# A change to a kernel

A Trainium2 kernel in raw Bass. Each change is traced through the code before it is run; then its result is given, and at the end why.

## The inputs

From the reference program:

~~~python
D_MODEL = 1024
BATCH = 1
SEQ = 1024
DEPTH = 1
DEC_BATCH = 1
DEC_SEQ = 64
PAST_LEN = 2048
CHUNK = 64
Q_BLOCK = 128
MIX_WIDTH = D_MODEL
DIFF_WIDTH = MIX_WIDTH // 2
SB_WIDTH = MIX_WIDTH - DIFF_WIDTH
DIFF_HEADS = 4
DIFF_QK_DIM = 64
DIFF_V_DIM = DIFF_WIDTH // DIFF_HEADS
DIFF_QK_WIDTH = DIFF_HEADS * 2 * DIFF_QK_DIM
SB_HEADS = 8
SB_HEAD_DIM = SB_WIDTH // SB_HEADS
IN_WIDTH = 2 * DIFF_QK_WIDTH + DIFF_WIDTH + 3 * SB_WIDTH
D_FF = -(-8 * D_MODEL // (3 * 256)) * 256
RMS_EPS = 1e-6
NEG_INF = -1e30
kernel_name = 'hymba_diff_stickbreak_stream_step'
_drawn_inputs = setup_inputs
def setup_inputs(seed: int = 0) -> dict:
    key = jax.random.key(seed)
    ks = jax.random.split(key, 20)
    f32 = jnp.float32
    nrm = lambda k, shape, scale: jax.random.normal(k, shape, f32) * scale
    return {
        'x_prompt': nrm(ks[0], (BATCH, SEQ, D_MODEL), 1.0),
        'x_sample': nrm(ks[1], (DEC_BATCH, DEC_SEQ, D_MODEL), 1.0),
        'cache_diff_k': nrm(ks[2], (DEPTH, DEC_BATCH, PAST_LEN, DIFF_HEADS, 2 * DIFF_QK_DIM), 1.0),
        'cache_diff_v': nrm(ks[3], (DEPTH, DEC_BATCH, PAST_LEN, DIFF_HEADS, DIFF_V_DIM), 1.0),
        'cache_sb_k': nrm(ks[4], (DEPTH, DEC_BATCH, PAST_LEN, SB_HEADS, SB_HEAD_DIM), 1.0),
        'cache_sb_v': nrm(ks[5], (DEPTH, DEC_BATCH, PAST_LEN, SB_HEADS, SB_HEAD_DIM), 1.0),
        'norm_attn_g': 1.0 + nrm(ks[6], (DEPTH, D_MODEL), 0.02),
        'w_in': nrm(ks[7], (DEPTH, D_MODEL, IN_WIDTH), D_MODEL ** -0.5),
        'lambda_q1': nrm(ks[8], (DEPTH, DIFF_QK_DIM), 0.1),
        'lambda_k1': nrm(ks[9], (DEPTH, DIFF_QK_DIM), 0.1),
        'lambda_q2': nrm(ks[10], (DEPTH, DIFF_QK_DIM), 0.1),
        'lambda_k2': nrm(ks[11], (DEPTH, DIFF_QK_DIM), 0.1),
        'diff_subln_g': 1.0 + nrm(ks[12], (DEPTH, DIFF_V_DIM), 0.02),
        'w_out': nrm(ks[13], (DEPTH, MIX_WIDTH, D_MODEL), MIX_WIDTH ** -0.5),
        'norm_ffn_g': 1.0 + nrm(ks[14], (DEPTH, D_MODEL), 0.02),
        'w_gate': nrm(ks[15], (DEPTH, D_MODEL, D_FF), D_MODEL ** -0.5),
        'w_up': nrm(ks[16], (DEPTH, D_MODEL, D_FF), D_MODEL ** -0.5),
        'w_down': nrm(ks[17], (DEPTH, D_FF, D_MODEL), D_FF ** -0.5),
        'norm_final_g': 1.0 + nrm(ks[18], (D_MODEL,), 0.02),
    }
def setup_inputs(seed=0):
    import zlib
    import numpy as np
    out = dict(_drawn_inputs(seed))
    spreads = {}
    factors = {'norm_attn_g': 2.734,
     'lambda_k1': 8.0,
     'lambda_q2': 8.0,
     'diff_subln_g': 6.046,
     'norm_ffn_g': 4.566,
     'norm_final_g': 8.402,
     'cache_diff_k': 8.0,
     'cache_diff_v': 8.0}
    for name, (base, spread) in spreads.items():
        noise = np.random.default_rng([zlib.crc32(name.encode()), seed]).standard_normal(out[name].shape)
        drawn = base * np.exp(spread * noise) if base else spread * noise
        out[name] = __import__('jax').numpy.asarray(drawn.astype(out[name].dtype))
    for name, factor in factors.items():
        out[name] = (out[name] * factor).astype(out[name].dtype)
    return out
~~~

## The kernel

This version passes the check below. Parts that the changes do not touch are left out, as marked.

~~~python
import itertools
import math
from contextlib import ExitStack
import concourse.bass as bass
from concourse import mybir
F32 = mybir.dt.float32
F32R = mybir.dt.float32r
ALU = mybir.AluOpType
ACT = mybir.ActivationFunctionType
AX = mybir.AxisListType
P = 128
CHUNK = 64
# ... lines 13 to 15 left out
BANK = 512
# ... lines 17 to 19 left out
    t0, n = tiles[i]
    return prompt[t0:t0 + n, :] if i < len(tiles) - 1 else sample[0:n, :]
def norm_rows_act(nc, act, src, junk, sumsq, done, count):
    if count:
        act.wait_ge(done, count)
    nc.scalar.activation(junk, src, ACT.Square, accum_out=sumsq).then_inc(done, 1)
# ... lines 26 to 30 left out
    tiles = token_tiles(t["seq"], t["dec"])
    dec = t["dec"]
    NT, T = len(tiles), t["seq"] + dec
    D = t["x_prompt"].shape[1]
    KD = D // P
    NG = t["w_in"].shape[1] // BANK
    w_in = t["w_in"].rearrange("(k p) n -> p k n", p=P)
    with ExitStack() as ctx:
        def sbuf(name, shape, dtype=F32):
            return ctx.enter_context(nc.sbuf_tensor(name, shape, dtype))
        def psum(name, shape):
            return ctx.enter_context(nc.psum_tensor(name, shape, F32))
        def sem(name):
            return ctx.enter_context(nc.semaphore(name))
        x_sb = sbuf("x_sb", [P, 3, D])
        xn = sbuf("xn", [P, 2, D])
        squares = sbuf("squares", [P, D])
        g_sb = sbuf("g_sb", [P, D])
        sumsq = sbuf("sumsq", [P, NT])
# ... lines 50 to 54 left out
        w_hi, w_lo = ([t["shared"][:, (2 * b + a) * KD * BANK:(2 * b + a + 1) * KD * BANK]
                       .rearrange("p (k n) -> p k n", k=KD) for b in range(2)] for a in range(2))
# ... lines 57 to 62 left out
        g_loaded = sem("g_loaded")
        squared = sem("squared")
        rstd_done = sem("rstd_done")
# ... lines 66 to 68 left out
        n_lo = sem("n_lo")
        w_hi_done = sem("w_hi_done")
        w_lo_done = sem("w_lo_done")
# ... lines 72 to 74 left out
        summed = sem("summed")
# ... lines 76 to 133 left out
            def square(i):
                n = tiles[i][1]
                act.wait_ge(x_loaded[i % 3], 16 * (i // 3 + 1))
                norm_rows_act(nc, act, x_sb[0:n, i % 3], squares[0:n], sumsq[0:n, i:i + 1], squared, i)
# ... lines 138 to 282 left out
    t0, n = token_tiles(t["seq"], t["dec"])[i]
    half = t["mixed1"].shape[1]
    landed = t["m_loaded"][i % 2]
# ... lines 286 to 291 left out
    seq, dec, past = t["seq"], t["dec"], t["past"]
    NU, ND, SPU = 8, 4, 5
# ... lines 294 to 374 left out
        for kind, table in (("prep", prep_at), ("shift", shift_at), ("wout", wout_at)):
# ... lines 376 to 397 left out
    raw_landed = []
    for e, (kind, piece) in enumerate(raw_list):
        raw_landed.append((raw_landed[e - RAW] if e >= RAW else 0) + 16 * raw_loads(kind, piece))
    with ExitStack() as ctx:
        def sbuf(name, shape, dtype=F32):
            return ctx.enter_context(nc.sbuf_tensor(name, shape, dtype))
        def psum(name, shape):
            return ctx.enter_context(nc.psum_tensor(name, shape, F32))
        def sem(name):
            return ctx.enter_context(nc.semaphore(name))
# ... lines 408 to 420 left out
        raw = t["staging"][:].rearrange("p (s i n) -> p s i n", s=RAW, n=P)
# ... lines 422 to 436 left out
        raw_loaded = t["raw_loaded"]
# ... lines 438 to 1010 left out
def mix(nc, t):
    tiles = token_tiles(t["seq"], t["dec"])
    NT = len(tiles)
    D = t["x_prompt"].shape[1]
# ... lines 1015 to 1020 left out
    with ExitStack() as ctx:
        def sbuf(name, shape, dtype=F32):
            return ctx.enter_context(nc.sbuf_tensor(name, shape, dtype))
        def psum(name, shape):
            return ctx.enter_context(nc.psum_tensor(name, shape, F32))
        def sem(name):
            return ctx.enter_context(nc.semaphore(name))
# ... lines 1028 to 1036 left out
        g_sb = sbuf("g3", [P, D])
        sumsq = sbuf("sumsq3", [P, NT])
# ... lines 1039 to 1046 left out
        h_loaded = [sem(f"h_loaded{i}") for i in range(NT)]
        g_loaded = sem("g_loaded3")
# ... lines 1049 to 1056 left out
        multiplied = sem("multiplied")
        h_added = sem("h_added")
        lows_added = sem("lows_added")
        squared = sem("squared3")
        rstd_done = sem("rstd_done3")
# ... lines 1062 to 1065 left out
        n_hi, n_lo, sums = t["n_hi"], t["n_lo"], t["sums"]
# ... lines 1067 to 1071 left out
            def load_h(j):
                m = tiles[j][1]
                if j >= 3:
                    sp.wait_ge(h_stored[j % 3], 16 * (j // 3))
                    sp.wait_ge(normed, j - 2)
                sp.dma_start(h_ring[0:m, j % 3], split_rows(tiles, t["x_prompt"], t["x_sample"], j)) \
                    .then_inc(h_loaded[j], 16)
# ... lines 1079 to 1100 left out
            def row_norm(i):
                n = tiles[i][1]
                pool.wait_ge(squared, i + 1)
                rstd_pool(nc, pool, ms[0:n, i:i + 1], sumsq[0:n, i:i + 1], rstd[0:n, i:i + 1],
                          t["neg_half"][0:n, 0:1], D, rstd_done, i)
# ... lines 1106 to 1229 left out
        def _(pe):
# ... lines 1231 to 1250 left out
            for i in range(NT):
# ... lines 1252 to 1255 left out
                for j in range(2):
# ... lines 1257 to 1259 left out
                    for k in range(KD):
# ... lines 1261 to 1271 left out
                        b_hi, b_lo = (x[:, k, j * BANK:(j + 1) * BANK] for x in (wo_hi, wo_lo))
                        nc.tensor.matmul(out, mT_hi[:, i % 2, k, 0:n], b_hi, start=(k == 0), stop=False)
                        nc.tensor.matmul(out, mT_hi[:, i % 2, k, 0:n], b_lo, start=False, stop=False)
                        last = nc.tensor.matmul(out, mT_lo[:, i % 2, k, 0:n], b_hi, start=False, stop=(k == KD - 1))
# ... lines 1276 to 1285 left out
def feed(nc, t):
    seq, dec = t["seq"], t["dec"]
    tiles = token_tiles(seq, dec)
    NT, T = len(tiles), seq + dec
    D = t["x_prompt"].shape[1]
    KD = D // P
    HK = KD // 2
    TH = t["half"]
    near = seq - TH
    CW = TH // 2
    WIDTH = HK * TH
    NF = t["w_gate"].shape[1] // P
    NU = NF
# ... lines 1299 to 1307 stand in the diff
        def psum(name, shape):
            return ctx.enter_context(nc.psum_tensor(name, shape, F32))
        def sem(name):
            return ctx.enter_context(nc.semaphore(name))
        staging, shared, blocks, raw_n, spare = t["staging"], t["shared"], t["blocks"], t["raw_n"], t["spare"]
        part_late = sbuf("part_late", [P, 2 * WIDTH], F32R)
        areas = t["areas"] + [part_late[:]]
        part_hi, part_lo = ([x[:, s * WIDTH:(s + 1) * WIDTH].rearrange("p (k n) -> p k n", k=HK) for x in areas]
# ... lines 1316 to 1323 left out
        aux = sbuf("aux", [P, TH + HK * P])
        first = aux[:, 0:TH]
        s4 = aux[:, TH:].rearrange("p (k n) -> p k n", n=P)
        s1, s2 = (staging[:, 2 * D + a * HK * P:2 * D + (a + 1) * HK * P].rearrange("p (k n) -> p k n", k=HK)
                  for a in range(2))
        pair_raw = t["pair_raw"]
# ... lines 1330 to 1354 stand in the diff
        n_hi, n_lo, sums = t["n_hi"], t["n_lo"], t["sums"]
        pair_loaded = t["pair_loaded"]
        w_sums = sem("w_sums")
        w_hi_done = sem("w_hi_done4")
        w_lo_done = sem("w_lo_done4")
        multiplied = sem("multiplied4")
# ... lines 1361 to 1366 left out
        c22_done = sem("c22_done")
        c21_done = sem("c21_done")
# ... lines 1369 to 1385 stand in the diff
        y_stored = sem("y_stored")
        block = ctx.enter_context(nc.Block())
# ... lines 1388 to 1390 left out
        def product_source(m):
            u, s = divmod(m, NPROD)
            a11, a12, a21, a22 = raw_parts(u)
            return ((a11, 0), (a12, 0), (s2, 2), (s1, 1), (a21, 3), (a22, 0), (s4, 4))[s]
        def done(u, s):
            return NPROD * u + s + 1
        @block.sync
        def _(sp):
            def load(u):
                if u == 1:
                    sp.wait_ge(n_lo, 3)
                    sp.wait_ge(sums, 6)
                elif u >= 2:
# ... lines 1404 to 1471 stand in the diff
            for m in range(M):
                pool.wait_ge(w_hi_done, m + 1)
# ... lines 1474 to 1493 stand in the diff
                u, s = divmod(m, NPROD)
                src, needs = product_source(m)
# ... lines 1496 to 1504 left out
            def split_n(k):
                src = (spare, raw_n[0][0], raw_n[0][1], raw_n[1][0], raw_n[1][1])[k - 2]
                if k < 6:
                    act.wait_ge(sums, (4, 3, 5, 6)[k - 2])
                nc.scalar.copy(part_hi[k], src).then_inc(n_hi, 1)
            def keep_first(u):
                if u >= 1:
                    act.wait_ge(p16_done, u)
                act.wait_ge(multiplied, done(u, 0))
                nc.scalar.copy(two(first), bank(u, 0)).then_inc(first_done, 1)
# ... lines 1515 to 1530 stand in the diff
            split_w(2)
            split_n(3)
            split_w(3)
            for n in range(M):
                u, s = divmod(n, NPROD)
# ... lines 1536 to 1538 left out
                    split_n(4 + s)
                if n + RING - 2 < M:
# ... lines 1541 to 1553 stand in the diff
                rest = slice(near, TH)
                b11, b12, b21, b22 = raw_n[0][0], raw_n[0][1], raw_n[1][0], raw_n[1][1]
                if k == 0:
                    nc.vector.tensor_tensor(b11[:, :, rest], b12[:, :, rest], b11[:, :, rest],
                                            ALU.subtract).then_inc(sums, 1)
                elif k == 1:
                    dve.wait_ge(sums, 3)
                    nc.vector.tensor_tensor(spare[:, :, rest], b22[:, :, rest], b11[:, :, rest],
                                            ALU.subtract).then_inc(sums, 1)
# ... lines 1563 to 1569 left out
            def split_n(k):
                src = (spare, raw_n[0][0], raw_n[0][1], raw_n[1][0], raw_n[1][1])[k - 2]
                dve.wait_ge(n_hi, k + 1)
                nc.vector.tensor_tensor(part_lo[k], src, part_hi[k].bitcast(F32), ALU.subtract).then_inc(n_lo, 1)
            def sum_w(u, k):
                a11, a12, a21, a22 = raw_parts(u)
# ... lines 1576 to 1583 left out
                dst, x, y, op = ((s1, a21, a22, ALU.add), (s2, s1, a11, ALU.subtract),
# ... lines 1585 to 1588 left out
            def sum_12(u):
                dve.wait_ge(multiplied, done(u, 1))
                dve.wait_ge(first_done, u + 1)
                if u == 0:
                    dve.wait_ge(n_lo, 4)
                if u == 1:
                    dve.wait_ge(n_lo, 5)
# ... lines 1596 to 1602 stand in the diff
                nc.vector.tensor_tensor(two(out(u)[:, 1]), bank(u, 2), two(first), ALU.add).then_inc(p16_done, 1)
            def sum_167(u):
                dve.wait_ge(multiplied, done(u, 4))
                dve.wait_ge(p16_done, u + 1)
                nc.vector.tensor_tensor(two(out(u)[:, 2]), bank(u, 4), two(out(u)[:, 1]),
                                        ALU.add).then_inc(p167_done, 1)
            def sum_165(u):
                c12 = two(out(u)[:, 1])
                nc.vector.tensor_tensor(c12, bank(u, 3), c12, ALU.add).then_inc(p165_done, 1)
# ... lines 1612 to 1615 left out
            def sum_1674(u):
                dve.wait_ge(multiplied, done(u, 5))
                c21 = two(out(u)[:, 2])
                nc.vector.tensor_tensor(c21, bank(u, 5), c21, ALU.add).then_inc(c21_done, 1)
            def sum_1653(u):
                dve.wait_ge(multiplied, done(u, 6))
                dve.wait_ge(p165_done, u + 1)
                c12 = two(out(u)[:, 1])
                nc.vector.tensor_tensor(c12, bank(u, 6), c12, ALU.add).then_inc(c12_done, 1)
            def hidden_values(u):
# ... lines 1626 to 1646 stand in the diff
            sum_n(1)
            sum_w(0, 0)
# ... lines 1649 to 1654 left out
            for u in range(NU):
# ... lines 1656 to 1659 left out
                    sum_w(0, 3)
                    split_n(5)
# ... lines 1662 to 1667 stand in the diff
                if u == 0:
                    split_n(6)
                    sum_w(1, 0)
                    sum_w(1, 1)
                if u + 1 < NU:
                    sum_w(u + 1, 2)
                sum_1674(u)
                if u + 1 < NU:
                    sum_w(u + 1, 3)
# ... lines 1677 to 1690 stand in the diff
            def product(u, s):
                m = NPROD * u + s
                if m >= 4:
                    old, r = divmod(m - 4, NPROD)
                    read = (first_done, c11_done, p16_done, c22_done, p167_done, c21_done, c12_done)[r]
                    pe.wait_ge(read, old + 1)
                if u == 0:
                    pe.wait_ge(n_lo, s + 1)
                pe.wait_ge(w_lo_done, m + 1)
                w_hi, w_lo = ring[m % RING]
                for c in range(2):
                    cols = slice(c * CW, (c + 1) * CW)
                    res = bank(u, s)[:, c]
                    for k in range(HK):
                        x_hi, x_lo = part_hi[s][:, k, cols], part_lo[s][:, k, cols]
                        nc.tensor.matmul(res, w_hi[:, k], x_hi, start=(k == 0), stop=False)
# ... lines 1707 to 1758 stand in the diff
    T = t["seq"] + t["dec"]
    with (
        nc.sbuf_tensor("ident", [P, P], F32) as ident,
        nc.sbuf_tensor("neg_half", [P, 4], F32) as neg_half,
        nc.sbuf_tensor("lam", [P, 8], F32) as lam,
        nc.semaphore("lam_dve") as lam_dve,
        nc.sbuf_tensor("staging", [P, 3 * D], F32) as staging,
        nc.sbuf_tensor("shared", [P, 2 * D * D // P], F32R) as shared,
        nc.semaphore("m_loaded0") as m_loaded0,
        nc.semaphore("m_loaded1") as m_loaded1,
# ... lines 1769 to 1771 left out
        nc.semaphore("parts_split_lo") as n_lo,
        nc.semaphore("part_sums") as sums,
        ExitStack() as ctx,
    ):
        stored = [ctx.enter_context(nc.semaphore(f"stored{i}")) for i in range(4)]
        raw_loaded = [ctx.enter_context(nc.semaphore(f"raw_loaded{i}")) for i in range(6)]
# ... lines 1778 to 1781 left out
        t["md"] = staging[:, 0:D].rearrange("p (s n) -> p s n", s=2)
        t["ms_raw"] = staging[:, D:2 * D].rearrange("p (s k n) -> p s k n", s=2, n=P)
        t["m1"] = staging[0:t["dec"], 2 * D:2 * D + half]
        t["squares_m"] = staging[:, 2 * D + half:3 * D]
        t["mixedT"] = nc.dram_tensor("mixedT", (half, T), F32, kind="Internal").ap()
        t["m_loaded"] = [m_loaded0, m_loaded1]
        t["pair_loaded"] = [pair_loaded0, pair_loaded1]
# ... lines 1789 to 1795 stand in the diff
        t["stored_all"] = [16 * len(range(s, outputs, 4)) for s in range(4)]
        t["raw_order"] = [4, 5] + sorted(range(4), key=lambda s: (s - outputs) % 4)
        t["wo_hi"], t["wo_lo"] = (shared[:, a:a + D * D // P].rearrange("p (k n) -> p k n", n=D)
                                  for a in (0, D * D // P))
        with nc.semaphore("cleared") as cleared, nc.Block() as block:
# ... lines 1801 to 1811 left out
        WIDTH = HK * TH
        with (
            nc.sbuf_tensor("blocks", [P, 5 * WIDTH], F32) as blocks,
            nc.sbuf_tensor("parts_early", [P, 6 * WIDTH], F32R) as parts_early,
        ):
# ... lines 1817 to 1820 left out
            areas = [parts_early[:, i * 2 * WIDTH:(i + 1) * 2 * WIDTH] for i in range(3)]
# ... lines 1822 to 1840 left out
    seq, dec, past, D = xp.shape[1], xs.shape[1], ck.shape[2], xp.shape[2]
# ... lines 1842 to 1855 left out
        rows = seq if "prompt" in name else dec
        shape = out_shapes.get(name, (rows, half))
# ... lines 1858 to 1865 left out
        for kind in "kv":
# ... lines 1867 to 1883 left out
~~~

## The check

Each version is built for the chip and then run in the instruction-level simulator with its race detector on. The run must end, and the outputs must be finite and agree with the reference within bounds. A version can fail by a data race, a semaphore race, a deadlock, NaN or inf, wrong values, a read of memory that it has not written, or a refusal by the build. The simulator fills memory that was never written with NaN and refuses most reads of bytes that still belong to an earlier tile. The race detector takes semaphore waits and drains, with what follows from them, as order. Queue order serves between TensorE's matmuls and transposes, except in the row-tile case below; on another engine it does not order a compute instruction's write after an earlier compute instruction's read, whatever the distance. It also counts as data races, when nothing orders them, two engines on one PSUM bank and 32-partition quadrant, reads included; two matmuls from different row tiles of one tiling mode into one bank and quadrant; and two Pool instructions in which different Q7 cores both read or both write the same 16 partitions, the cores being counted from each operand's start partition. A wait on an engine's compute instruction covers its earlier compute instructions. Most reads of SBUF or PSUM bytes last written under another tensor's name are refused, padding included.

## Change 1, to the kernel above

~~~diff
--- before.py
+++ after.py
@@ -1299,9 +1299,33 @@
     NPROD = 7
     M = NPROD * NU
     RING = 6
-    G = NF // 2
-    NY = 2 * NT
     AREAS = 7
+    NP = NF // 2
+    HT = seq // 2
+    TT = HT // P
+    GROUPS = [range(k, min(k + 4, NP)) for k in range(0, NP, 4)]
+    NG = len(GROUPS)
+    SLOTS, RAWS, NBANK = 12, 4, 6
+    EXTRA = NPROD
+    entries = []
+    for q in range(NPROD):
+        for ks in GROUPS:
+            entries += [(q, k) for k in ks]
+            if q == 0:
+                entries += [(EXTRA, k) for k in ks]
+    NE = len(entries)
+    TAKEN_BY = (("y11", "y12", "y21", "y22"), ("y11",), ("y12",), ("y12", "y21", "y22"), ("y12", "y22"),
+                ("y21", "y22"), ("y21",))
+    entry_of = {what: e for e, what in enumerate(entries)}
+    a_count = list(itertools.accumulate(int(q != EXTRA) for q, _ in entries))
+    def steps_until(q, k):
+        return ((q % NPROD) * NG + k // 4 + 1) * TT
+    def summed(name, q, r):
+        return TT * sum(name in names for names in TAKEN_BY[:q]) + r + 1
+    def step_of(q, r):
+        return (q * NG + NG - 1) * TT + r + 1
+    def last_group(q):
+        return entry_of[q, GROUPS[-1][0]]
     with ExitStack() as ctx:
         def sbuf(name, shape, dtype=F32):
             return ctx.enter_context(nc.sbuf_tensor(name, shape, dtype))
@@ -1330,25 +1354,37 @@
         gate = blocks[:, 3 * WIDTH:3 * WIDTH + 4 * TH].rearrange("p (b n) -> p b n", n=TH)
         hidden = blocks[:, 4 * WIDTH:4 * WIDTH + 4 * TH].rearrange("p (b n) -> p b n", n=TH)
         ps = psum("ps_up", [P, 4, 2, BANK])
-        ps_y = ps[:].rearrange("p a b n -> p (a b) n")
         def bank(u, s):
             return ps[:, (NPROD * u + s) % 4, :, 0:CW]
         def two(x):
             return x.rearrange("p (c n) -> p c n", c=2)
+        s_sums = blocks[:, 0:4 * HT].rearrange("p (b n) -> p b n", n=HT)
+        t_sums = blocks[:, WIDTH:WIDTH + 2 * D].rearrange("p (f n) -> p f n", f=2)
+        even, odd = (blocks[:, 4 * WIDTH + f * T:4 * WIDTH + (f + 1) * T] for f in range(2))
         h_all = blocks[:, 0:NT * D].rearrange("p (i n) -> p i n", n=D)
-        squares, g_sb = staging[:, 2 * D:3 * D], staging[:, D:2 * D]
-        def hT_place(f):
-            return 1 if f and f % 2 == 0 else 0
-        def hT_count(f):
-            return f // 2 if hT_place(f) else (f + 3) // 2
-        def hT_raw(f):
-            return blocks[:, NT * D:NT * D + T] if hT_place(f) else staging[:, 0:T]
-        def wd_raw(f):
-            return aux[:, 0:D] if f % 2 else staging[:, 2 * D:3 * D]
-        def area(f):
-            x = areas[f % AREAS]
-            hi, lo, w_hi, w_lo = itertools.accumulate((0, T + dec, T - dec, D))
-            return x[:, hi:hi + T + dec], x[:, lo:lo + T - dec], x[:, w_hi:w_hi + D], x[:, w_lo:w_lo + D]
+        ps_y = ps[:].rearrange("p a b n -> p (a b) n")
+        sample_raw = blocks[:, NT * D:NT * D + NF * dec].rearrange("p (f n) -> p f n", n=dec)
+        sample = part_late[:, 0:2 * NF * dec].rearrange("p (f n) -> p f n", n=2 * dec)
+        g_sb = sbuf("g4", [P, D])
+        squares = ps_y[:, 2:4].rearrange("p a n -> p (a n)")
+        raw_landed = []
+        for e, (q, k) in enumerate(entries):
+            raw_landed.append((raw_landed[e - RAWS] if e >= RAWS else 0) + (16 if q == EXTRA else 32))
+        norm_order = list(range(TT)) + [NT - 1] + list(range(TT, NT - 1))
+        def norm_entry(i):
+            return last_group(4) + 6 + norm_order.index(i)
+        def raw(e):
+            s = e % RAWS
+            x = staging[:, s * D:(s + 1) * D] if s < 3 else aux[:, 0:D]
+            return x[:, 0:HT], x[:, HT:]
+        def slot(e):
+            s = e % SLOTS
+            x = areas[s // 2][:, s % 2 * WIDTH:]
+            return [x[:, j * BANK:(j + 1) * BANK] for j in range(4)]
+        def result(n):
+            return ps_y[:, (4 + n % NBANK) % 8]
+        def sample_result(j):
+            return ps_y[:, 2 + j]
         sumsq = sbuf("sumsq4", [P, NT])
         ms = sbuf("ms4", [P, NT])
         rstd = sbuf("rstd4", [P, NT])
@@ -1369,17 +1405,26 @@
         c12_done = sem("c12_done")
         hidden_done = sem("hidden_done")
         hidden_stored = sem("hidden_stored")
-        hT_loaded = [sem(f"hT_loaded{i}") for i in range(2)]
-        wd_loaded = [sem(f"wd_loaded{i}") for i in range(2)]
-        f_hi = sem("f_hi")
-        h_lo = sem("h_lo")
-        h_lo_s = sem("h_lo_s")
-        wd_lo_done = sem("wd_lo_done")
+        wd_loaded = sem("wd_loaded")
+        t_made = sem("t_made")
+        t_stored = sem("t_stored")
+        s_made = sem("s_made")
+        s_stored = sem("s_stored")
+        raw_loaded = [sem(f"raw_loaded4{i}") for i in range(RAWS)]
+        a_hi_done = sem("a_hi_done")
+        a_lo_done = sem("a_lo_done")
+        b_hi_done = sem("b_hi_done")
+        b_lo_done = sem("b_lo_done")
+        sample_loaded = sem("sample_loaded")
+        sample_hi_done = sem("sample_hi_done")
+        sample_lo_done = sem("sample_lo_done")
+        sample_done = sem("sample_done")
+        sample_low = sem("sample_low")
+        sample_added = sem("sample_added")
+        step_done = sem("step_done")
+        corners = {name: sem(f"{name}_summed") for name in ("y11", "y12", "y21", "y22")}
         h_loaded = [sem(f"h_back{i}") for i in range(NT)]
         g_loaded = sem("g_loaded4")
-        y_done = sem("y_done")
-        y_added = sem("y_added")
-        lows_added = sem("lows_added4")
         squared = sem("squared4")
         rstd_done = sem("rstd_done4")
         y_normed = sem("y_normed")
@@ -1404,68 +1449,99 @@
                     sp.wait_ge(w_lo_done, NPROD * (u - 2) + 6)
                     sp.wait_ge(w_sums, 4 * (u - 1))
                 load_pair(t, sp, u, pair_raw[u % 2])
+            def load_weights(p):
+                sp.wait_ge(n_lo, AREAS)
+                if p:
+                    sp.wait_ge(t_stored, 16 * p)
+                src = t["w_down"].rearrange("(f p) n -> p f n", p=P)[:, 2 * p:2 * p + 2]
+                sp.dma_start(t_sums, src).then_inc(wd_loaded, 16)
+            def store_t(p):
+                sp.wait_ge(t_made, 4 * (p + 1))
+                sp.dma_start(t["t_dram"][p], t_sums).then_inc(t_stored, 16)
             def store_hidden(p):
                 sp.wait_ge(hidden_done, p + 1)
-                dst = t["hT_dram"].rearrange("(f p) n -> p f n", p=P)[:, 2 * p:2 * p + 2]
-                sp.dma_start(dst, hidden.rearrange("p (f b) n -> p f (b n)", f=2)).then_inc(hidden_stored, 16)
-            def load_f(f):
-                if f == 0:
+                dst = t["s_dram"][:, p].rearrange("j p n -> p j n")
+                both = hidden.rearrange("p (f b) n -> p f (b n)", f=2)
+                sp.dma_start(dst[:, 0:2], both[:, :, 0:HT]).then_inc(hidden_stored, 16)
+                sp.dma_start(dst[:, 6], odd[:, HT:seq]).then_inc(hidden_stored, 16)
+                sp.dma_start(t["sample_dram"][:, 2 * p:2 * p + 2], both[:, :, seq:T]).then_inc(hidden_stored, 16)
+            def store_s(p):
+                sp.wait_ge(s_made, 4 * (p + 1))
+                dst = t["s_dram"][:, p].rearrange("j p n -> p j n")
+                sp.dma_start(dst[:, 2:6], s_sums).then_inc(s_stored, 16)
+            def load_entry(e):
+                q, k = entries[e]
+                if e < 2:
                     sp.wait_ge(w_lo_done, NPROD * (NU - 2) + 6)
                     sp.wait_ge(w_sums, 4 * (NU - 1))
-                if f == 1:
-                    sp.wait_ge(h_lo, f)
-                    sp.wait_ge(h_lo_s, f)
-                if f == 2:
-                    sp.wait_ge(hidden_stored, 16 * (NU // 2))
-                if f >= 3:
-                    sp.wait_ge(h_lo, f - 1)
-                    sp.wait_ge(h_lo_s, f - 1)
-                sp.wait_ge(hidden_stored, 16 * (f // 2 + 1))
-                sp.dma_start(hT_raw(f), t["hT_dram"][f * P:(f + 1) * P, :]).then_inc(hT_loaded[hT_place(f)], 16)
-                if f == 0:
+                elif e == 2:
                     sp.wait_ge(w_lo_done, NPROD * (NU - 1) + 4)
                     sp.wait_ge(w_sums, 4 * NU)
-                if f == 1:
+                elif e == 3:
+                    sp.wait_ge(w_lo_done, M)
                     sp.wait_ge(p16_done, NU)
-                if f >= 2:
-                    sp.wait_ge(wd_lo_done, f - 1)
-                sp.dma_start(wd_raw(f), t["w_down"][f * P:(f + 1) * P, :]).then_inc(wd_loaded[f % 2], 16)
+                else:
+                    sp.wait_ge(a_lo_done, a_count[e - RAWS])
+                    sp.wait_ge(b_lo_done, e - RAWS + 1)
+                a_raw, b_raw = raw(e)
+                landed = raw_loaded[e % RAWS]
+                if q != EXTRA:
+                    sp.wait_ge(hidden_stored, 48 * (k + 1))
+                    sp.wait_ge(s_stored, 16 * (k + 1))
+                    sp.dma_start(a_raw, t["s_dram"][q, k]).then_inc(landed, 16)
+                rows = [t["w_down"][f * P:(f + 1) * P] for f in (2 * k, 2 * k + 1)]
+                t_even, t_odd = t["t_dram"][k, :, 0], t["t_dram"][k, :, 1]
+                left, right = slice(0, HT), slice(HT, D)
+                if 3 <= q < NPROD:
+                    sp.wait_ge(t_stored, 16 * (k + 1))
+                src = (rows[0][:, left], rows[1][:, left], rows[1][:, right], t_odd[:, right], t_even[:, left],
+                       t_even[:, right], t_odd[:, left], rows[0][:, right])[q]
+                sp.dma_start(b_raw, src).then_inc(landed, 16)
             def load_h(i):
                 t0, n = tiles[i]
                 if i == 0:
-                    sp.wait_ge(n_lo, AREAS)
+                    sp.wait_ge(s_stored, 16 * NP)
+                if i == 2:
+                    sp.wait_ge(t_stored, 16 * NP)
                 if i == 4:
                     sp.wait_ge(w_lo_done, M)
                 if i == 6:
                     sp.wait_ge(hidden_done, NU // 2)
                 if i == 8:
-                    sp.wait_ge(hidden_stored, 16 * (NU // 2))
+                    sp.wait_ge(hidden_stored, 48 * NP)
                 sp.wait_ge(t["h_stored"][i % 3], 16 * (i // 3 + 1))
                 sp.dma_start(h_all[0:n, i], t["h_dram"][t0:t0 + n, :]).then_inc(h_loaded[i], 16)
-            load(1)
-            for p in range(NU // 2):
-                for u in (2 * p + 2, 2 * p + 3):
-                    if u < NU:
-                        load(u)
-                if p == NU // 2 - 1:
-                    for i in range(4):
-                        load_h(i)
-                    load_f(0)
-                    load_h(4)
-                    load_h(5)
-                    load_f(1)
-                store_hidden(p)
-            for i in range(6, NT):
-                load_h(i)
-            for f in range(2, NF):
-                load_f(f)
-            sp.wait_ge(h_lo, NF)
-            sp.dma_start(g_sb, t["norm_final_g"].partition_broadcast(P)).then_inc(g_loaded, 16)
-            for i in range(NT):
+            def store_y(i):
                 n = tiles[i][1]
-                sp.wait_ge(y_normed, i + 1)
+                sp.wait_ge(y_normed, norm_order.index(i) + 1)
                 sp.dma_start(split_rows(tiles, t["y_prompt"], t["y_sample"], i), h_all[0:n, i]) \
                     .then_inc(y_stored, 16)
+            load(1)
+            for p in range(NP):
+                if 2 * p + 2 < NU:
+                    load(2 * p + 2)
+                load_weights(p)
+                if 2 * p + 3 < NU:
+                    load(2 * p + 3)
+                else:
+                    for e in range(RAWS):
+                        load_entry(e)
+                store_t(p)
+                store_hidden(p)
+                store_s(p)
+            sp.wait_ge(hidden_stored, 48 * NP)
+            sp.wait_ge(s_made, 4 * NP)
+            sp.dma_start(sample_raw, t["sample_dram"]).then_inc(sample_loaded, 16)
+            sp.dma_start(g_sb[:], t["norm_final_g"].partition_broadcast(P)).then_inc(g_loaded, 16)
+            for e in range(RAWS, NE):
+                load_entry(e)
+                if e - RAWS < NT:
+                    load_h(e - RAWS)
+                for i in norm_order[:TT + 1]:
+                    if e == min(norm_entry(i) + 6, NE - 1):
+                        store_y(i)
+            for i in norm_order[TT + 1:]:
+                store_y(i)
             sp.wait_ge(y_stored, 16 * NT)
         @block.gpsimd
         def _(pool):
@@ -1474,20 +1550,24 @@
                 w_hi, w_lo = ring[m % RING]
                 nc.gpsimd.tensor_tensor(w_lo, product_source(m)[0], w_hi.bitcast(F32),
                                         ALU.subtract).then_inc(w_lo_done, 1)
-            for f in range(NF):
-                hT_hi, hT_lo, w_hi, w_lo = area(f)
-                pool.wait_ge(f_hi, 2 * f + 1)
-                nc.gpsimd.tensor_tensor(hT_hi[:, T:], hT_raw(f)[:, seq:], hT_hi[:, seq:T].bitcast(F32),
-                                        ALU.subtract).then_inc(h_lo_s, 1)
-                nc.gpsimd.tensor_tensor(hT_lo, hT_raw(f)[:, 0:seq], hT_hi[:, 0:seq].bitcast(F32),
-                                        ALU.subtract).then_inc(h_lo, 1)
-                pool.wait_ge(f_hi, 2 * f + 2)
-                nc.gpsimd.tensor_tensor(w_lo, wd_raw(f), w_hi.bitcast(F32), ALU.subtract).then_inc(wd_lo_done, 1)
-            for i in range(NT):
+            def low_a(e):
+                hi, lo, _, _ = slot(e)
+                pool.wait_ge(a_hi_done, a_count[e])
+                nc.gpsimd.tensor_tensor(lo, raw(e)[0], hi.bitcast(F32), ALU.subtract).then_inc(a_lo_done, 1)
+            def row_norm(c):
+                i = norm_order[c]
                 n = tiles[i][1]
-                pool.wait_ge(squared, i + 1)
+                pool.wait_ge(squared, c + 1)
                 rstd_pool(nc, pool, ms[0:n, i:i + 1], sumsq[0:n, i:i + 1], rstd[0:n, i:i + 1],
-                          t["neg_half"][0:n, 0:1], D, rstd_done, i)
+                          t["neg_half"][0:n, 0:1], D, rstd_done, c)
+            for e, (q, k) in enumerate(entries):
+                if q != EXTRA:
+                    low_a(e)
+                for c, i in enumerate(norm_order[:TT + 1]):
+                    if e == norm_entry(i) + 1:
+                        row_norm(c)
+            for c in range(TT + 1, NT):
+                row_norm(c)
         @block.scalar
         def _(act):
             def split_w(m):
@@ -1515,16 +1595,28 @@
             def gate_values(u):
                 act.wait_ge(c12_done, u + 1)
                 nc.scalar.activation(gate, gate, ACT.Silu).then_inc(gate_done, 1)
-            def split_f(f):
-                hT_hi, _, w_hi, _ = area(f)
-                if f < AREAS:
-                    act.wait_ge(multiplied, done(NU - 1, f))
+            def high(e):
+                q, k = entries[e]
+                if e < SLOTS:
+                    act.wait_ge(multiplied, done(NU - 1, e // 2))
                 else:
-                    act.wait_ge(y_done, NY * ((f - AREAS) // 2 + 1))
-                act.wait_ge(hT_loaded[hT_place(f)], 16 * hT_count(f))
-                nc.scalar.copy(hT_hi[:, 0:T], hT_raw(f)).then_inc(f_hi, 1)
-                act.wait_ge(wd_loaded[f % 2], 16 * (f // 2 + 1))
-                nc.scalar.copy(w_hi, wd_raw(f)).then_inc(f_hi, 1)
+                    act.wait_ge(step_done, steps_until(*entries[e - SLOTS]))
+                act.wait_ge(raw_loaded[e % RAWS], raw_landed[e])
+                a_hi, _, b_hi, _ = slot(e)
+                if q != EXTRA:
+                    nc.scalar.copy(a_hi, raw(e)[0]).then_inc(a_hi_done, 1)
+                nc.scalar.copy(b_hi, raw(e)[1]).then_inc(b_hi_done, 1)
+            def high_sample():
+                act.wait_ge(sample_loaded, 16)
+                nc.scalar.copy(sample[:, :, 0:dec], sample_raw).then_inc(sample_hi_done, 1)
+            def square(c):
+                i = norm_order[c]
+                n = tiles[i][1]
+                act.wait_ge(sample_added, 2)
+                if i < NT - 1:
+                    for name, q in (("y12", 4), ("y11", 1)) if i < TT else (("y21", NPROD - 1), ("y22", 5)):
+                        act.wait_ge(corners[name], summed(name, q, i % TT))
+                norm_rows_act(nc, act, h_all[0:n, i], squares[0:n], sumsq[0:n, i:i + 1], squared, c)
             split_w(0)
             split_w(1)
             split_n(2)
@@ -1541,13 +1633,15 @@
                     split_w(n + RING - 2)
                 if s == 1 and u % 2 == 1:
                     gate_values(u - 1)
-            for f in range(NF):
-                split_f(f)
-            act.wait_ge(wd_lo_done, NF)
-            for i in range(NT):
-                n = tiles[i][1]
-                act.wait_ge(y_added, NY * (G - 1) + 2 * (i + 1))
-                norm_rows_act(nc, act, h_all[0:n, i], squares[0:n], sumsq[0:n, i:i + 1], squared, i)
+            for e in range(NE):
+                high(e)
+                if e == SLOTS - 1:
+                    high_sample()
+                for c, i in enumerate(norm_order[:TT + 1]):
+                    if e == norm_entry(i):
+                        square(c)
+            for c in range(TT + 1, NT):
+                square(c)
         @block.vector
         def _(dve):
             def sum_n(k):
@@ -1596,7 +1690,7 @@
                 if u % 2 == 0 and u >= 2:
                     dve.wait_ge(hidden_done, u // 2)
                 if u % 2 == 1 and u >= 3:
-                    dve.wait_ge(hidden_stored, 16 * (u // 2))
+                    dve.wait_ge(hidden_stored, 48 * (u // 2))
                 nc.vector.tensor_tensor(two(out(u)[:, 0]), bank(u, 1), two(first), ALU.add).then_inc(c11_done, 1)
             def sum_16(u):
                 dve.wait_ge(multiplied, done(u, 2))
@@ -1626,21 +1720,65 @@
                 dve.wait_ge(gate_done, u // 2 + 1)
                 dve.wait_ge(c12_done, u + 1)
                 nc.vector.tensor_tensor(hidden, hidden, gate, ALU.mult).then_inc(hidden_done, 1)
-            def add_tile(g, i):
+            def sum_s(p):
+                dve.wait_ge(hidden_done, p + 1)
+                if p == 0:
+                    dve.wait_ge(n_lo, AREAS)
+                else:
+                    dve.wait_ge(s_stored, 16 * p)
+                a11, a21, a12, a22 = even[:, 0:HT], even[:, HT:seq], odd[:, 0:HT], odd[:, HT:seq]
+                d4, d2, d1, d3 = (s_sums[:, b] for b in range(4))
+                nc.vector.tensor_tensor(d1, a21, a22, ALU.add).then_inc(s_made, 1)
+                nc.vector.tensor_tensor(d3, a11, a21, ALU.subtract).then_inc(s_made, 1)
+                dve.wait_ge(s_made, 4 * p + 1)
+                nc.vector.tensor_tensor(d2, d1, a11, ALU.subtract).then_inc(s_made, 1)
+                dve.wait_ge(s_made, 4 * p + 3)
+                nc.vector.tensor_tensor(d4, a12, d2, ALU.subtract).then_inc(s_made, 1)
+            def sum_t(p):
+                dve.wait_ge(wd_loaded, 16 * (p + 1))
+                b11, b12, b21, b22 = (t_sums[:, f, a:a + HT] for f in range(2) for a in (0, HT))
+                nc.vector.tensor_tensor(b11, b12, b11, ALU.subtract).then_inc(t_made, 1)
+                dve.wait_ge(t_made, 4 * p + 1)
+                nc.vector.tensor_tensor(b12, b22, b12, ALU.subtract).then_inc(t_made, 1)
+                dve.wait_ge(t_made, 4 * p + 2)
+                nc.vector.tensor_tensor(b22, b22, b11, ALU.subtract).then_inc(t_made, 1)
+                dve.wait_ge(t_made, 4 * p + 3)
+                nc.vector.tensor_tensor(b21, b21, b22, ALU.subtract).then_inc(t_made, 1)
+            def low_b(e):
+                _, _, hi, lo = slot(e)
+                dve.wait_ge(b_hi_done, e + 1)
+                nc.vector.tensor_tensor(lo, raw(e)[1], hi.bitcast(F32), ALU.subtract).then_inc(b_lo_done, 1)
+            def low_sample():
+                dve.wait_ge(sample_hi_done, 1)
+                nc.vector.tensor_tensor(sample[:, :, dec:2 * dec], sample_raw, sample[:, :, 0:dec].bitcast(F32),
+                                        ALU.subtract).then_inc(sample_lo_done, 1)
+            def add_result(q, r):
+                ps = result(TT * q + r)
+                places = {"y11": h_all[:, r, 0:HT], "y12": h_all[:, r, HT:D],
+                          "y21": h_all[:, TT + r, 0:HT], "y22": h_all[:, TT + r, HT:D]}
+                dve.wait_ge(step_done, step_of(q, r))
+                if q == 0:
+                    dve.wait_ge(h_loaded[r], 16)
+                    dve.wait_ge(h_loaded[TT + r], 16)
+                for name in TAKEN_BY[q]:
+                    if summed(name, q, r) > TT:
+                        dve.wait_ge(corners[name], summed(name, q, r) - TT)
+                    place = places[name]
+                    nc.vector.tensor_tensor(place, ps, place, ALU.add).then_inc(corners[name], 1)
+            def add_sample():
+                dve.wait_ge(sample_done, 2)
+                dve.wait_ge(h_loaded[NT - 1], 16)
+                for j in range(2):
+                    hh = h_all[0:dec, NT - 1, j * BANK:(j + 1) * BANK]
+                    nc.vector.tensor_tensor(hh, sample_result(j)[dec:2 * dec], hh, ALU.add).then_inc(sample_low, 1)
+                for j in range(2):
+                    hh = h_all[0:dec, NT - 1, j * BANK:(j + 1) * BANK]
+                    dve.wait_ge(sample_low, j + 1)
+                    nc.vector.tensor_tensor(hh, sample_result(j)[0:dec], hh, ALU.add).then_inc(sample_added, 1)
+            def final_norm(c):
+                i = norm_order[c]
                 n = tiles[i][1]
-                if g == 0:
-                    dve.wait_ge(h_loaded[i], 16)
-                for j in range(2):
-                    y = NY * g + 2 * i + j
-                    dve.wait_ge(y_done, y + 1)
-                    hh = h_all[0:n, i, j * BANK:(j + 1) * BANK]
-                    if i == NT - 1:
-                        nc.vector.tensor_tensor(hh, ps_y[n:2 * n, (4 + y) % 8], hh, ALU.add).then_inc(lows_added, 1)
-                        dve.wait_ge(lows_added, 2 * g + j + 1)
-                    nc.vector.tensor_tensor(hh, ps_y[0:n, (4 + y) % 8], hh, ALU.add).then_inc(y_added, 1)
-            def final_norm(i):
-                n = tiles[i][1]
-                dve.wait_ge(rstd_done, 2 * (i + 1))
+                dve.wait_ge(rstd_done, 2 * (c + 1))
                 nc.vector.scalar_tensor_tensor(h_all[0:n, i], h_all[0:n, i], rstd[0:n, i:i + 1], g_sb[0:n],
                                                ALU.mult, ALU.mult).then_inc(y_normed, 1)
             sum_n(0)
@@ -1662,6 +1800,8 @@
                 elif u + 1 < NU:
                     sum_w(u + 1, 0)
                     sum_w(u + 1, 1)
+                if u % 2:
+                    sum_t(u // 2)
                 sum_167(u)
                 sum_165(u)
                 sum_1675(u)
@@ -1677,14 +1817,26 @@
                 sum_1653(u)
                 if u % 2:
                     hidden_values(u)
-            for g in range(G - 1):
-                for i in range(NT):
-                    add_tile(g, i)
-            dve.wait_ge(g_loaded, 16)
-            for i in range(NT):
-                add_tile(G - 1, i)
-                if i >= 1:
-                    final_norm(i - 1)
+                    sum_s(u // 2)
+            for e in range(NE):
+                low_b(e)
+                if e == SLOTS - 1:
+                    low_sample()
+                for q in range(NPROD - 1):
+                    r = e - last_group(q) - 4
+                    if 0 <= r < TT:
+                        add_result(q, r)
+                    if q == 2 and r == TT:
+                        add_sample()
+                for c, i in enumerate(norm_order[:TT + 1]):
+                    if e == norm_entry(i) + 2:
+                        if c == 0:
+                            dve.wait_ge(g_loaded, 16)
+                        final_norm(c)
+            for r in range(TT):
+                add_result(NPROD - 1, r)
+                if r >= 1:
+                    final_norm(TT + r)
             final_norm(NT - 1)
         @block.tensor
         def _(pe):
@@ -1707,52 +1859,65 @@
                         nc.tensor.matmul(res, w_hi[:, k], x_lo, start=False, stop=False)
                         last = nc.tensor.matmul(res, w_lo[:, k], x_hi, start=False, stop=(k == HK - 1))
                 last.then_inc(multiplied, 1)
-            def free_bank(y):
-                if y < 2:
+            def free_bank(n):
+                if n < 2:
                     pe.wait_ge(c22_done, NU)
-                elif y < 4:
+                elif n < 4:
                     pe.wait_ge(p167_done, NU)
-                elif y < 6:
+                elif n < 6:
                     pe.wait_ge(c21_done, NU)
-                elif y < 8:
-                    pe.wait_ge(c12_done, NU)
                 else:
-                    pe.wait_ge(y_added, y - 7)
-            def down(g):
-                fs = (2 * g, 2 * g + 1)
-                for f in fs:
-                    pe.wait_ge(h_lo, f + 1)
-                    pe.wait_ge(h_lo_s, f + 1)
-                    pe.wait_ge(wd_lo_done, f + 1)
-                for i in range(NT):
-                    t0, n = tiles[i]
-                    for j in range(2):
-                        y = NY * g + 2 * i + j
-                        free_bank(y)
-                        res = ps_y[:, (4 + y) % 8]
-                        cols = slice(j * BANK, (j + 1) * BANK)
-                        for f in fs:
-                            hT_hi, hT_lo, w_hi, w_lo = area(f)
-                            b_h, b_l = w_hi[:, cols], w_lo[:, cols]
-                            start, stop = f == fs[0], f == fs[1]
-                            if i == NT - 1:
-                                both = hT_hi[:, t0:t0 + 2 * n]
-                                if start:
-                                    nc.tensor.matmul(res, both, b_h, start=True, stop=False)
-                                    nc.tensor.matmul(res[0:n], both[:, 0:n], b_l, start=False, stop=False)
-                                else:
-                                    nc.tensor.matmul(res[0:n], both[:, 0:n], b_l, start=False, stop=False)
-                                    last = nc.tensor.matmul(res, both, b_h, start=False, stop=True)
-                                continue
-                            nc.tensor.matmul(res, hT_hi[:, t0:t0 + n], b_h, start=start, stop=False)
-                            nc.tensor.matmul(res, hT_hi[:, t0:t0 + n], b_l, start=False, stop=False)
-                            last = nc.tensor.matmul(res, hT_lo[:, t0:t0 + n], b_h, start=False, stop=stop)
-                        last.then_inc(y_done, 1)
+                    q, r = divmod(n - NBANK, TT)
+                    last = TAKEN_BY[q][-1]
+                    pe.wait_ge(corners[last], summed(last, q, r))
+            def down(q, g, r):
+                if g == 0:
+                    free_bank(TT * q + r)
+                res = result(TT * q + r)
+                for k in GROUPS[g]:
+                    e = entry_of[q, k]
+                    if r == 0:
+                        pe.wait_ge(a_lo_done, a_count[e])
+                        pe.wait_ge(b_lo_done, e + 1)
+                    a_hi, a_lo, b_hi, b_lo = slot(e)
+                    rows = slice(r * P, (r + 1) * P)
+                    nc.tensor.matmul(res, a_hi[:, rows], b_hi, start=(k == 0), stop=False)
+                    nc.tensor.matmul(res, a_hi[:, rows], b_lo, start=False, stop=False)
+                    last = nc.tensor.matmul(res, a_lo[:, rows], b_hi, start=False, stop=(k == NP - 1))
+                last.then_inc(step_done, 1)
+            def down_sample(q, k, j, first, final):
+                e = entry_of[q, k]
+                if q == EXTRA:
+                    pe.wait_ge(b_lo_done, e + 1)
+                f = 2 * k + (1 if q in (1, 2) else 0)
+                both = sample[:, f]
+                _, _, b_hi, b_lo = slot(e)
+                res = sample_result(j)
+                if first:
+                    nc.tensor.matmul(res, both, b_hi, start=True, stop=False)
+                    nc.tensor.matmul(res[0:dec], both[:, 0:dec], b_lo, start=False, stop=False)
+                    return
+                nc.tensor.matmul(res[0:dec], both[:, 0:dec], b_lo, start=False, stop=False)
+                last = nc.tensor.matmul(res, both, b_hi, start=False, stop=final)
+                if final:
+                    last.then_inc(sample_done, 1)
             for u in range(NU):
                 for s in range(NPROD):
                     product(u, s)
-            for g in range(G):
-                down(g)
+            for q in range(NPROD):
+                for g in range(NG):
+                    for r in range(TT):
+                        if r == TT - 1 and q < 3:
+                            if q == 0 and g == 0:
+                                pe.wait_ge(sample_lo_done, 1)
+                                pe.wait_ge(c12_done, NU)
+                            for k in GROUPS[g]:
+                                if q == 0:
+                                    down_sample(0, k, 0, k == 0, False)
+                                    down_sample(EXTRA, k, 1, k == 0, False)
+                                else:
+                                    down_sample(q, k, q - 1, False, k == NP - 1)
+                        down(q, g, r)
 def encoder_step(nc, t):
     D = t["x_prompt"].shape[1]
     tiles = token_tiles(t["seq"], t["dec"])
@@ -1789,7 +1954,10 @@
         t["n_hi"], t["n_lo"], t["sums"] = n_hi, n_lo, sums
         t["h_stored"] = [ctx.enter_context(nc.semaphore(f"h_stored{i}")) for i in range(3)]
         t["h_dram"] = nc.dram_tensor("h_dram", (T, D), F32, kind="Internal").ap()
-        t["hT_dram"] = nc.dram_tensor("hT_dram", (t["w_gate"].shape[1], T), F32, kind="Internal").ap()
+        pairs = t["w_gate"].shape[1] // (2 * P)
+        t["s_dram"] = nc.dram_tensor("s_dram", (7, pairs, P, t["seq"] // 2), F32, kind="Internal").ap()
+        t["t_dram"] = nc.dram_tensor("t_dram", (pairs, P, 2, D), F32, kind="Internal").ap()
+        t["sample_dram"] = nc.dram_tensor("sample_dram", (P, 2 * pairs, t["dec"]), F32, kind="Internal").ap()
         t["stored"], t["raw_loaded"], t["o_stored"] = stored, raw_loaded, o_stored
         outputs = 6 * len(tiles)
         t["stored_qk"] = [16 * len(range(s, 2 * len(tiles), 4)) for s in range(4)]
~~~

### Trace

1. Hunks in order.
 - Constants: NP=11 pairs (D_FF=2816, NF=NU=22), HT=512, TT=4, GROUPS 4+4+3 (NG=3), 12 slots, 4 raws, 6 banks, 88 entries, TAKEN_BY.
 - Buffers: `s_sums`, `t_sums`, `even`/`odd`, `sample_raw`, `sample`, `g_sb`, `squares` in PSUM, `raw`, `slot`, `result`.
 - Semaphores: new set.
 - sync: `load_weights`, `store_t`, `store_hidden`, `store_s`, `load_entry`, `load_h`, `store_y`.
 - Pool: `low_a`, `row_norm`. Scalar: `high`, `high_sample`, `square`.
 - Vector: `sum_s`, `sum_t`, `low_b`, `add_result`, `add_sample`. Tensor: `down`, `down_sample`.
 - DRAM: `s_dram`, `t_dram`, `sample_dram`.

2. Sizes. T=1088. TH is not printed, but `hidden` holds 4·TH viewed as two rows of T, so 2·TH=T, TH=544; HK=4, WIDTH=2176, CW=272. `blocks` is 10880 floats. `h_all` takes 9·1024=9216; `sample_raw` takes 9216 to 10624, inside. `sample` needs 2·22·64=2816 of 4352. `slot`: 2048 of 2176; 12 slots use areas 0–5, so `part_late` (area 6) is free for `sample`. `aux` is 544+512=1056, so `aux[:, 0:D]` fits. New `g_sb` adds 4 KiB per partition; the total cannot be formed from the printed lines.

3. Algebra. T terms: b11'=b12-b11=t1 (even left), b12'=b22-b12=t3 (even right), b22'=b22-t1=t2 (odd right), b21'=b21-t2 (odd left), the negative of the usual t4. S: s1=a21+a22, s2=s1-a11, s3=a11-a21, s4=a12-s2. `s_dram` index: 0 a11, 1 a12 (from `both[:, :, 0:HT]`), 2 s4, 3 s2, 4 s1, 5 s3, 6 a22. Products: q0 a11·b11, q1 a12·b21, q2 s4·b22, q3 s2·t2, q4 s1·t1, q5 s3·t3, q6 a22·(b21-t2). Winograd: c11=P1+P2; c12=P1+s2t2+s1t1+s4b22; c21=P1+s2t2+s3t3-a22(t2-b21), and -(t2-b21)=b21-t2, so plus; c22=P1+s2t2+s3t3+s1t1. TAKEN_BY matches: q0 all, q1 y11, q2 y12, q3 y12,y21,y22, q4 y12,y22, q5 y21,y22, q6 y21. Weights source: q0 row0 left=b11, q1 row1 left=b21, q2 row1 right=b22, q3 odd right=t2, q4 even left=t1, q5 even right=t3, q6 odd left, EXTRA row0 right=b12. Tokens split by rows, hidden features by even/odd pair: `even[:, HT:seq]`=a21, `odd[:, 0:HT]`=a12. Correct.

4. `sum_t` ordering. Third op reads b22 (op 2 reads it, no write) and b11 written; waits 4p+2. Second op overwrites b12 which op 1 read, after `t_made` ≥ 4p+1. Fourth waits 4p+3. Good. In `sum_s`, d1 and d3 are independent; d2 waits 4p+1, but could count 1 be met by d3? The increments come from one in-order engine, so d1 lands first. d4 waits 4p+3. Slots: `d4, d2, d1, d3` at 0..3 land at `dst[:, 2:6]`, in order. `hidden` written by the previous op: waits `hidden_done` p+1.

5. `blocks` reuse. `s_sums` covers 0–2048, that is block 0, and `t_sums` 2176–4224, block 1. These held raw parts (`raw_n`/`spare`), guarded by `n_lo ≥ AREAS`=7, which follows every split read; `load_weights(0)` waits for it. But is `n_lo` 7 reached without needing `sum_t`? `split_n(6)` on Vector runs at u=0; `sum_t(0)` at u=1. `sum_s(0)` at u=1's end waits `n_lo` 7. Where the `gate` and `out(u)` buffers sit: `gate` at 6528, `hidden` at 8704; no overlap with blocks 0 and 1. `first` is in aux.

6. sync order for deadlock. `load(1)`; p=0: `load(2)`, `load_weights(0)` (n_lo 7), `load(3)`, `store_t(0)`, `store_hidden(0)`, `store_s(0)`. `load(3)` waits `w_lo_done ≥ 7+6`=13 and `w_sums ≥ 8`, reached in unit 1. `w_sums` 8 comes from `sum_w(1,3)`, done in iteration u=0. Splits of unit 1 need `load(1)` only. `sum_t(0)` in u=1 needs `wd_loaded` 16: `load_weights(0)` waits `n_lo` 7 (u=0) and is preceded by `load(2)`, waiting w_lo_done 6 and w_sums 4. Fine. In u=1 Vector does `sum_w(2,0)` before `sum_t(0)`; needs `load(2)`. In u=2, `sum_w(3,0)` needs `load(3)`, whose waits are from unit 1. `load(4)` comes after `store_s(0)`, which needs `s_made` 4 at the end of u=1; `load(4)` waits w_lo_done 20 and is needed at u=3. `load_weights(1)` after it waits `t_stored` 16 and is needed at u=3 by `sum_t(1)`. But `load(4)` waits for `w_lo_done ≥ 20` and w_sums 12, produced in u=1 and u=2 work. `sum_w(4,0)` in u=3 precedes `sum_t(1)`. No cycle.

7. End of the loop, p=10: `load(22)` and `load(23)` absent; `load_weights(10)`, then `load_entry(0..3)`, then `store_t(10)`, `store_hidden(10)`. Entry 0 waits w_lo_done 7·20+6=146 and `w_sums` 84, then `hidden_stored ≥ 48·1` and `s_stored ≥ 16`: pair 0, already stored. Entries 0–3 are (0,0..3). Entry 2 waits w_lo_done 151 and w_sums 88 (staging's s1, s2 read by products up to s=3); entry 3 waits w_lo_done 154 and `p16_done` 22. Do these need `store_t(10)` or `store_hidden(10)`? They need unit 21's splits, whose ring slots need PE products, which need Vector sums. `sum_t(10)` needs `load_weights(10)`, already issued. In u=21 `sum_12` waits `hidden_stored ≥ 48·10`, pairs 0–9, stored in earlier p. For u=3 the wait is 48·1, and `store_hidden(0)` precedes. All of unit 21 can run; `s4` in aux is read by s=6, covered by w_lo_done 154 and `first` by `p16_done`. The ring readers: splits on Scalar read aux raw too, before the low part. Closes, with no cycle.

8. `hidden` and `even`/`odd` overwritten. `out(u)` even u for u=2 waits `hidden_done`, and odd u waits `hidden_stored`. Which holds `hidden`? By `hidden, gate`, odd u writes `hidden`. `sum_s` of pair p reads it on Vector; the overwrite two units later by `sum_12` on the same Vector is a write after read, needing a wait. `sum_12(3)` waits p16/`hidden_stored` 48, not `s_made`. However between them Vector ops wait: `sum_s(p)`'s last op reads a12 and is the fourth; afterwards does Vector wait on something following it? For u=3, `sum_12(3)` needs `multiplied(3,1)`, needing `w_lo_done` of unit 3. A wait on an engine's compute instruction covers its earlier compute instructions, and product (3,1)'s earlier product (3,0) waits on bank reads of unit 2. `product` m=22 (3,1) waits for unit 2's `p167_done` ≥ 3, a Vector instruction after `sum_s(0)`. Closed.

9. `store_hidden` increments `hidden_stored` three times by 16; the waits are 48-multiples. Could pair p+1's increments fill pair p's count? `store_hidden(1)` waits `hidden_done` 2, which follows `sum_12(3)` waiting `hidden_stored` 48. So pair 0 has fully landed first; the wait is exact. `load_entry(0)` at p=10 waits 48, past then. Entry 1 needs 96, and so on; only pairs ≤10 and values at every multiple are settled by the chain. `s_stored`: `sum_s(p)` waits 16·p before the next `s_made`. `t_stored`: `load_weights(p)` waits 16·p. `wd_loaded` likewise. Good.

10. Raw loads share `raw_loaded[s]` by two DMAs of 16 each (one for an EXTRA entry), with the wait at the full `raw_landed[e]`. The next use waits `a_lo_done` and `b_lo_done` for e-4, which follow the Scalar copies that waited the full amount. Is the raw read by `high` copies ordered? The low parts wait on both his. For an EXTRA previous entry, `a_count[e-4]` counts earlier ones. Closes. `raw_loaded4{i}` names differ from `raw_loaded{i}`.

11. Slots. `high(e)` for e<12 waits `multiplied done(21, e//2)`: area e//2 serves product s=e//2. e≥12 waits `step_done` of e-12's group: entries 0–3 (0,0..3), 4–7 EXTRA 0..3, 8–11 (0,4..7), 12–15 EXTRA 4–7, 16–18 (0,8..10), 19–21 EXTRA, 22.. q=1. e=16 reuses slot 4, EXTRA 0, waiting steps_until(7,0)=`(0·3+0+1)·4`=4; EXTRA readers run at r==TT-1 before `down(q,g,3)`, and PE order places them before step 4's last matmul. Lows: Pool and Vector write lo after hi. PE reads of old lo were before step_done; Pool waits `a_hi_done`, after. Sample reads of q=1,2 are also at r=3 of the same group. Good. Forward dependence: group (0,0) at r=3 needs entries up to 7; they need slots only <12. Group (0,1) needs up to 15; 12–15 need step 4. Group (0,2) up to 21: 16–19 step 4, 20–21 (slots of 8,9) step 8. Fine.

12. PE `down`: a `pe.wait_ge(a_lo_done, a_count[e])` at r==0. For EXTRA, `b_lo_done` e+1; b_hi precedes. First matmul of the sample waits `sample_lo_done` 1 and `c12_done` 22. `high_sample` runs after `high(11)`; e=11 needs `multiplied` (21,5). `sample` in area 6: last product reads area 6 until `multiplied` 154. Does `high_sample` wait for it? It waits `sample_loaded`, whose DMA waits `s_made` 44, which follows `hidden_done` 11 → `c12_done` 22 → multiplied(21,6). Good. `sample_raw` at `blocks` 9216–10624 overlaps `hidden` (8704–10880): DMA waits `hidden_stored` 528 and `s_made` 44. Good.

13. Banks. `result(n)`=(4+n%6)%8: 4,5,6,7,0,1. The sample uses 2,3, also later `squares`. Unit 21 uses bank pairs (147+s)%4: s=0→3, 1→0, 2→1, 3→2, 4→3, 5→0, 6→1. So banks 4,5 (pair 2) last by s=3, c22/`p165`; 6,7 pair 3 by s=4; 0,1 pair 0 by s=5; 2,3 pair 1 by s=6. `free_bank`: n<2 `c22_done`, n<4 `p167_done`, n<6 `c21_done`, sample `c12_done`. `read` in `product` at r=3 also uses c22_done. Match. n≥6: n=6 → q,r=(0,0), last name y22 count summed=1. Good; for q=6, n=24..27 → (4,2),(4,3),(5,0),(5,1).

14. Can `add_result` wait stall? Within one group g loop, `down(q,g,r)` for r=0..3 keeps four banks open across groups, six banks total: free. Next q's banks n=4,5 free, n=6,7 need q=0's r=0,1 adds at e=`last_group(0)`+4. last_group(0)=entry of (0,8)=16, so adds at e=20..23 on Vector after `low_b(20)`. `low_b(20)` needs step 8; `low_b(23)` needs `high(23)`, slot 11, step 8. `add_result(0,r)` needs step (0·3+2)·4+r+1=9..12, which need entries ≤21 only at r=3 (EXTRA 21). add at e=20 (r=0) needs step 9: entries 16–18. Add at e=21 r=1: step 10. e=22 r=2: step 11. e=23 r=3: step 12 needs `b_lo` 21. All lows are issued before. q=1: last_group(1)=30; adds at e=34..37; `low_b(34)` slot of 22 needs steps_until(1,0)=16, which needs q=1 group 0 r=0..3, bank frees from q=0's r 0,1, done at e=20,21. Good.

15. `add_sample` at q=2, e=last_group(2)+8: q=2 entries 33–43, last_group 41, e=49. `sample_done` ≥2: final at q=1 and q=2's last group. The final matmul of q=1 increments; q=2's second. Reached. h tiles loaded by `load_h(e-4)` for e=4..12, h_loaded[8] before e=13. Does sync block there? `load_h(0)` waits `s_stored` 176; others similar and `w_lo_done`, fine. `h_all` tiles 0,1 span 0–2048 (s_sums); tile 2 starts at 2048, and 2048–2176 is block 0 gap, `t_sums` 2176–4224 covers tiles 2–4; `load_h(2)` waits `t_stored` 176. Tiles 4–6: block 2 (4352–6528) holds pair raw or `out` of something; waits `w_lo_done` M and `hidden_done`. Tile 6 (6144–7168) touches gate. Tile 8 at 8192–9216 touches `hidden`. Tile 7 7168–8192 gate, after `hidden_done`. Is `sample_raw`, 9216 on, apart from tile 8? Yes.

16. Sample matmul flags. Bank 2: at q=0 k=0 `both` start=True writes 128 partitions, rows 0–63 hi·b_hi, 64–127 lo·b_hi, then hi·b_lo in 0–63. j=0 uses q=0 (f=2k, left) and q=1 (f=2k+1, left); j=1 uses EXTRA (f=2k, right) and q=2 (f odd, right). `final` at k=10. Sum is complete. `add_sample` reads partitions 64–127 of PSUM with h partitions 0–63: one SBUF input only, so no two-SBUF-quadrant hazard.

17. Norm. `norm_entry(i)`=last_group(4)+6+c. last_group(4)=41+22=63; q=6's last entry is 87, so NE=88, last_group(5)=74. c=0..4 → e=69..73. y11 and y12 for tile r<4: last y12 add is q=4, at e=67..70. `square(c)` waits corners y12 `summed("y12",4,r)` = 4·(0,2,3 → 3)+r+1=13+r. For c=0 Scalar at e=69 after `high(69)` waits Vector's add at e=67, whose low_b(67) is past. For c=3, e=72, add at e=70. Fine. c=4 is the sample, `sample_added` 2. `final_norm(c)` at e=norm_entry+2=71..75 waits `rstd_done` 2(c+1); Pool `row_norm(c)` at e+1=70..74. Vector at 71 waits on Pool after low_a(70), which needs high(70): slot of 58, step group (3,4): fine. Scalar at 69+: high(70) next. No cycle.

18. `squares` in PSUM banks 2,3, written by Scalar 1024 floats across two banks, fp32, junk output. Other users: the sample, read by Vector, closed by `sample_added` 2. `norm_rows_act` waits `squared` c. The Trainium skill permits Scalar fp32 PSUM writes and says one instruction may reach further banks for reads; a write crossing into the next bank of the same partition was measured too. Does another engine touch banks 2,3 meanwhile? `result` never does. `g_sb[0:n]` full shape is fine.

19. Tail. `square(c)` c≥5, tiles 4..7: waits y21 `summed("y21",6,r)`: q0,q3,q5 =3 → 12+r+1, y22 `summed("y22",5,r)`: q0,q3,q4 → 13+r. Vector: q=5 adds at e=78..81, then `add_result(6,r)` and `final_norm(TT+r)` for r≥1: final_norm(5), (6), (7), then `final_norm(8)`. c=5 is tile 4: norm_order[5]=TT. r=1 → c=5. Right. `store_y` for the first five at e=75..79, the rest after. Sync at e=75 waits `y_normed`, from Vector at e=71; needs entries ≤73ish. Fine, `y_normed` count = c+1 in order.

20. `add_result` chain: for name with previous q, waits summed-TT, same place written by the same r earlier. For q=0 `summed` ≤4, no wait. `final_norm` reads after `rstd_done`. `add_result` op on PSUM plus SBUF. Two names of one q write distinct places. Corner waits on intermediate counts: one in-order engine.

21. DRAM order. `load_entry` reads q=3..6 of `t_dram` after `t_stored`; EXTRA is index 7 and excluded. s_dram after stores landed. `sample_dram` is whole after 528. Shapes: `s_dram[:, p]` is (7,P,512) to p j n, `dst[:, 6]` P×512 with `odd[:, HT:seq]`: matches. Within `hidden` view, `even`=first T, matching `both[:,0]`. `t_dram[p]` (P,2,D) fits.

22. Weighing. No fault found. The riskiest access is `sample` and `slot` reuse over the parts, closed by `multiplied` done(21, e//2) and `s_made`; next, `sum_12` overwriting `hidden` after `sum_s`, closed by product's `p167_done` wait. SBUF growth of 4 KiB rests on unseen room. The forecast is that the version passes.

Verdict before the run: it passes the check (chance of passing: 77 in 100).

### Result

The version passed the check.

## Why change 1 passed

A near version failed with a semaphore race:

~~~text
SemaphoreRace: DVE (I-11601) waits for semaphore $217 hidden_stored >= 16, which can be met by SP (I-9183) (incremented it to 16) and also by SP (I-9185) (incremented it to 48): on hardware the wait may pass after either.
~~~

From that version to this one:

~~~diff
--- before.py
+++ after.py
@@ -1691,5 +1691,5 @@
                     dve.wait_ge(hidden_done, u // 2)
                 if u % 2 == 1 and u >= 3:
-                    dve.wait_ge(hidden_stored, 16 * (u // 2))
+                    dve.wait_ge(hidden_stored, 48 * (u // 2))
                 nc.vector.tensor_tensor(two(out(u)[:, 0]), bank(u, 1), two(first), ALU.add).then_inc(c11_done, 1)
             def sum_16(u):
~~~

The easiest place to break is the reuse of `hidden`. `store_hidden` used to raise `hidden_stored` by 16 per pair in one DMA; now three DMAs raise it, 16 each, for `both[:, :, 0:HT]`, `odd[:, HT:seq]` and `both[:, :, seq:T]`. `dve.wait_ge(hidden_stored, 48 * (u // 2))` in `sum_12` keeps it right: at u=3 it asks for 48, all three stores of pair 0. Pair 1 cannot fill that count, because `store_hidden(1)` waits for `hidden_done` 2, which follows this wait on the Vector engine.

The near version keeps `16 * (u // 2)`, so u=3 waits for 16. The message names this wait as met by I-9183 (to 16) and by I-9185 (to 48), likely the first and third of those stores. The deciding rule is the message's: a wait that different increments can meet is a race, unless each increment that it did not count is ordered after the wait or after the increments that it counted; the three stores of a pair are not so ordered. The Trainium skill adds the chip's side: DMAs from one engine need not complete in order, and two in flight on one semaphore can fill a count together. The wait could therefore pass while a store still reads `hidden`, which the next pair's sums go on to overwrite (definition of `out` not printed; harm on a chip not run).

The trace in hindsight. The forecast was right. Step 9 decided it: three increments per pair, waits at multiples of 48, and `store_hidden(1)` held behind the wait for 48.

Step 8 says "`sum_12(3)` waits p16/`hidden_stored` 48"; the printed waits are `multiplied`, `first_done` and `hidden_stored`. Its closing chain holds: product 22 waits for `p167_done` 3.

Step 17 says "slot of 58, step group (3,4)"; entry 58 is (4,3), in group 0 of q=4, so the wait is `steps_until(4, 3)` = 52. The conclusion stands.

Step 5 on the former contents of blocks 0 and 1, and step 15 on block 2, rest on left-out lines. The pass settles, for the checker, those reuses and step 2's open space total.

To carry over. When a change splits one DMA into several that raise the same semaphore, recompute each wait on it, also those in another engine's stream, to the full count of the group, and check that the next group's increments are ordered after that wait or after the increments that it counts.
